# A change to a kernel

A Trainium2 kernel in Tile. Each change is traced through the code before it is run; then its result is given, and at the end why.

## The inputs

From the reference program:

~~~python
D_MODEL = 1024
BATCH = 1
SEQ = 1024
DEPTH = 1
CHUNK = 64
GLA_HEADS = 4
GLA_DK = 64
GLA_DV = 128
GLA_GATE_RANK = 16
GLA_TAU = 16.0
ATT_HEADS = 8
ATT_DH = 64
IDX_HEADS = 8
IDX_DH = 32
TOPK_MAX = 256
Q_BLOCK = CHUNK
REL_BUCKETS = 32
REL_MAX_DIST = 128
N_GROUPS = 4
EXPERTS_PER_GROUP = 8
N_EXPERTS = N_GROUPS * EXPERTS_PER_GROUP
EXPERT_TOPK = 2
D_EXPERT = 128
EPS = 1e-6
GLA_QK_W = GLA_HEADS * GLA_DK
GLA_V_W = GLA_HEADS * GLA_DV
ATT_W = ATT_HEADS * ATT_DH
IDX_Q_W = IDX_HEADS * IDX_DH
SPLITS = (GLA_QK_W, GLA_QK_W, GLA_V_W, GLA_V_W, GLA_GATE_RANK, ATT_W, ATT_W, ATT_W, IDX_Q_W, IDX_DH, IDX_HEADS, D_MODEL, D_MODEL)
D_IN = 2 * GLA_QK_W + 2 * GLA_V_W + GLA_GATE_RANK + 3 * ATT_W + IDX_Q_W + IDX_DH + IDX_HEADS + 2 * D_MODEL
kernel_name = 'hybrid_gla_dsa_hmoe_block'
_drawn_inputs = setup_inputs
def setup_inputs(seed: int = 0) -> dict:
    key = jax.random.key(seed)
    ks = jax.random.split(key, 20)
    f32 = jnp.float32
    def nrm(k, shape, scale):
        return jax.random.normal(k, shape, f32) * scale
    def gain(k, shape):
        return 1.0 + 0.02 * jax.random.normal(k, shape, f32)
    L = DEPTH
    return {
        'x': nrm(ks[0], (BATCH, SEQ, D_MODEL), 1.0),
        'g_mix': gain(ks[1], (L, D_MODEL)),
        'w_in': nrm(ks[2], (L, D_MODEL, D_IN), D_MODEL ** -0.5),
        'w_alpha2': nrm(ks[3], (L, GLA_GATE_RANK, GLA_QK_W), GLA_GATE_RANK ** -0.5),
        'b_alpha': nrm(ks[4], (L, GLA_QK_W), 0.1),
        'g_gla': gain(ks[5], (L, GLA_DV)),
        'w_br_gla': nrm(ks[6], (L, GLA_V_W, D_MODEL), GLA_V_W ** -0.5),
        'g_q': gain(ks[7], (L, ATT_DH)),
        'g_k': gain(ks[8], (L, ATT_DH)),
        'rel_bias': nrm(ks[9], (REL_BUCKETS, ATT_HEADS), 0.3),
        'w_br_att': nrm(ks[10], (L, ATT_W, D_MODEL), ATT_W ** -0.5),
        'w_out': nrm(ks[11], (L, D_MODEL, D_MODEL), D_MODEL ** -0.5),
        'g_ffn': gain(ks[12], (L, D_MODEL)),
        'w_rg': nrm(ks[13], (L, D_MODEL, N_GROUPS), D_MODEL ** -0.5),
        'b_rg': nrm(ks[14], (L, N_GROUPS), 0.01),
        'w_re': nrm(ks[15], (L, D_MODEL, N_EXPERTS), D_MODEL ** -0.5),
        'b_re': nrm(ks[16], (L, N_EXPERTS), 0.01),
        'w_gate': nrm(ks[17], (L, N_EXPERTS, D_MODEL, D_EXPERT), D_MODEL ** -0.5),
        'w_up': nrm(ks[18], (L, N_EXPERTS, D_MODEL, D_EXPERT), D_MODEL ** -0.5),
        'w_down': nrm(ks[19], (L, N_EXPERTS, D_EXPERT, D_MODEL), D_EXPERT ** -0.5),
    }
def setup_inputs(seed=0):
    import zlib
    import numpy as np
    out = dict(_drawn_inputs(seed))
    spreads = {}
    factors = {'g_gla': 2.875, 'g_q': 8.0, 'g_k': 8.0, 'b_rg': 10.686, 'b_re': 3.551, 'rel_bias': 3.717}
    for name, (base, spread) in spreads.items():
        noise = np.random.default_rng([zlib.crc32(name.encode()), seed]).standard_normal(out[name].shape)
        drawn = base * np.exp(spread * noise) if base else spread * noise
        out[name] = jnp.asarray(drawn.astype(out[name].dtype))
    for name, factor in factors.items():
        out[name] = (out[name] * factor).astype(out[name].dtype)
    return out
~~~

## The kernel

This version passes the check below. Parts that the changes do not touch are left out, as marked.

~~~python
import math
from contextlib import ExitStack
import numpy as np
import concourse.bass as bass
import concourse.tile as tile
from concourse import mybir
from concourse.bass import ds
from concourse._compat import with_exitstack
F32 = mybir.dt.float32
F32R = mybir.dt.float32r
BF16 = mybir.dt.bfloat16
I32 = mybir.dt.int32
AF = mybir.ActivationFunctionType
ALU = mybir.AluOpType
AX = mybir.AxisListType
PSUM = bass.MemoryType.PSUM
DRAM = bass.MemoryType.DRAM
SCHED = mybir.DependencyInfo(mybir.DependencyClass.NoSync, mybir.DependencyReason.SCHED_ONLY)
SYNC = mybir.DependencyInfo(mybir.DependencyClass.Sync, mybir.DependencyReason.SCHED_ONLY)
P = 128
G_KB, Q1_KB, TOP_KB = 92, 64, 51.5
T = 1024
D = 1024
NT = T // P
KT = D // P
H = 8
EPS = 1e-6
NEG = -1e30
SENT = -3.0e38
R = 96
OOB = 1 << 20
NE = 32
NB = 10
SLOTS = (NB + 1) * R
C_QA, C_KA, C_VA, C_RA, C_ALR = 0, 256, 512, 1024, 1536
C_QB, C_KB, C_VB, C_QI, C_GA, C_GB = 1552, 2064, 2576, 3088, 3384, 4408
def _bucket(rel):
    n = np.abs(rel)
    nf = np.maximum(n, 1).astype(np.float32)
    large = 8 + (np.log(nf / np.float32(8)) / np.float32(math.log(16.0)) * np.float32(8)).astype(np.int32)
    large = np.minimum(large, 15)
    return np.where(rel > 0, 16, 0) + np.where(n < 8, n, large)
_COLS = [("ident", P), ("suf", P), ("lt", P), ("ones", P), ("cmask", P), ("ind2", 2), ("iota_e", NE),
         ("tok", NT), ("tie8", 8), ("tie4", 4), ("thr", NB), ("pid", 1)]
_OFF = {}
# ... lines 46 to 49 left out
C_W = _o
def _constants():
    c = np.zeros((P, C_W), np.float32)
    p = np.arange(P)
    def put(name, v):
        o, w = _OFF[name]
        c[:, o:o + w] = v
# ... lines 57 to 72 left out
    oh[:, 512 + NE * NB:] = np.tile(np.arange(NB) + 1, NE)[None, :]
# ... lines 74 to 79 left out
def block_kernel(ctx, tc, x, g_mix, w_in, w_alpha2, b_alpha, g_gla, w_br_gla, g_q, g_k, rel_bias, w_br_att,
# ... lines 81 to 84 left out
    w_in, w_br_gla, w_br_att, w_out = w_in[0], w_br_gla[0], w_br_att[0], w_out[0]
    w_gate, w_up, w_down = w_gate[0], w_up[0], w_down[0]
    sb = ctx.enter_context(tc.tile_pool(name="sb", bufs=1))
    psA = ctx.enter_context(tc.tile_pool(name="psA", bufs=2, space=PSUM))
    psB = ctx.enter_context(tc.tile_pool(name="psB", bufs=3, space=PSUM))
    psC = ctx.enter_context(tc.tile_pool(name="psC", bufs=1, space=PSUM))
    drp = ctx.enter_context(tc.tile_pool(name="drp", bufs=1, space=DRAM))
    G = sb.tile([P, G_KB * 256], F32, name="G")
    q1s = ctx.enter_context(ExitStack())
    Q1 = q1s.enter_context(tc.tile_pool(name="q1", bufs=1, reuse_waits="tile")).tile([P, Q1_KB * 256], F32R, name="Q1")
    def V(kb, n, dt=F32):
        o = int(kb * 256)
        assert o + n <= G_KB * 256
        a = G[:, o:o + n]
        return a if dt is F32 else a.bitcast(dt)
    def Q(kb, n):
        return Q1[:, int(kb * 256):int(kb * 256) + n]
    phase = ctx.enter_context(ExitStack())
    def new_phase(name):
        phase.close()
        return phase.enter_context(tc.tile_pool(name=name, bufs=1, reuse_waits="tile"))
    def dump(name, ap):
        if name in dbg:
            nc.sync.dma_start(dbg[name], ap)
    def bankA(name):
        return psA.tile([P, 2, 512], F32, tag="A", name=name)
    def bankB(name):
        return psB.tile([P, 512], F32, tag="B", name=name)
    def bankC(name):
        return psC.tile([P, 512], F32, tag="C", name=name)
    def f(ap):
        return ap.bitcast(F32)
    cc = V(0, C_W)
    nc.sync.dma_start(cc, cst)
    def C(name):
        o, w = _OFF[name]
        return cc[:, o:o + w]
    ident = C("ident")
    co = [C_W]
    def small(n, dt=F32):
        o = co[0]
        co[0] += n
        assert co[0] <= 12 * 256, co[0]
        a = G[:, o:o + n]
        return a if dt is F32 else a.bitcast(dt)
    sm_i = {}
    def ring(name, n, bufs):
        if name not in sm_i:
            sm_i[name] = [[small(n) for _ in range(bufs)], 0]
        r = sm_i[name]
        r[1] += 1
        return r[0][(r[1] - 1) % bufs]
# ... lines 137 to 140 left out
    MAGIC = 0x5F3759DF
    def rsqrt(dst, ss, n, w):
        v, t, r = (ring(f"{k}_{w}", w, 2) for k in ("nv", "nt", "nr"))
        nc.vector.tensor_scalar(v, ss, 1.0 / n, EPS, op0=ALU.mult, op1=ALU.add)
        nc.vector.tensor_scalar(r.bitcast(I32), v.bitcast(I32), 1, None, op0=ALU.logical_shift_right)
        nc.vector.tensor_scalar(r.bitcast(I32), r.bitcast(I32), -1.0, float(MAGIC), op0=ALU.mult, op1=ALU.add)
        for k in range(3):
            nc.vector.tensor_mul(t, r, r)
            nc.vector.scalar_tensor_tensor(t, t, -0.5, v, op0=ALU.mult, op1=ALU.mult)
            nc.vector.scalar_tensor_tensor(dst if k == 2 else r, t, 1.5, r, op0=ALU.add, op1=ALU.mult)
    nc.scalar.preload_act_table_set("natural_log_exp_and_others")
    def rstd_of(dst, ss, n):
        nc.scalar.activation(dst, ss, AF.Ln, scale=1.0 / n, bias=epsc)
        nc.scalar.activation(dst, dst, AF.Exp, scale=-0.5)
    Q2t = new_phase("top1").tile([P, 32 * 256], F32R, name="Q2")
    side = ctx.enter_context(ExitStack())
    def new_side(name):
        side.close()
        return side.enter_context(tc.tile_pool(name=name, bufs=1, side="right", reuse_waits="tile"))
    def Q2(kb, n):
        return Q2t[:, int(kb * 256):int(kb * 256) + n]
    hnh = Q(0, 8192).rearrange("p (k t) -> p k t", k=KT)
    hnl = Q(32, 8192).rearrange("p (k t) -> p k t", k=KT)
    gmix = V(81, 1024)
    nc.sync.dma_start(gmix, g_mix.to_broadcast([P, D]))
    def wchunk(raw, hi, lo, kt, n, parts, eng=None):
        r3, hi, lo = (t.rearrange("p (k c) -> p k c", k=kt) for t in (raw, hi, lo))
        c0 = 0
        for src, w in parts:
            nc.sync.dma_start(r3[:, :, c0:c0 + w], src.rearrange("(k p) c -> p k c", p=P))
            c0 += w
        nc.scalar.activation(hi, r3, AF.Copy)
        (eng or nc.vector).tensor_sub(lo, r3, f(hi))
        return hi, lo
    def mm3(o, kt, lh, ll, rh, rl):
        seq = []
        for k in range(kt):
            seq += [(lh(k), rh(k)), (lh(k), rl(k)), (ll(k), rh(k))]
        for i, (a, b) in enumerate(seq):
            nc.tensor.matmul(o, a, b, start=(i == 0), stop=(i == len(seq) - 1))
    def tcproj(o, i, wh, wl, c0, n):
        s = slice(i * P, (i + 1) * P)
        mm3(o, KT, lambda k: hnh[:, k, s], lambda k: hnl[:, k, s],
            lambda k: wh[:, k, c0:c0 + n], lambda k: wl[:, k, c0:c0 + n])
    wslot = [0]
    def next_w(kt, n, parts):
        b = 16 * (wslot[0] % 2)
        wslot[0] += 1
        eng = nc.gpsimd if wslot[0] > 8 else None
        return wchunk(V(29, kt * n), Q2(b, kt * n), Q2(b + 8, kt * n), kt, n, parts, eng)
    IW = 312
    s1 = new_side("side1")
    KL = 5
    rawi, wih = (t.rearrange("p (k c) -> p k c", k=KT) for t in (V(29, KT * IW), Q2(0, KT * IW)))
    wils = [t.rearrange("p (k c) -> p k c", c=IW) for t in (Q2(9.75, KL * IW), s1.tile([P, (KT - KL) * IW], F32R, name="wil")[:, :])]
# ... lines 196 to 213 left out
    kist = s1.tile([P, 1024], F32R, name="kist")[:, :]
    qst = [s1.tile([P, 1024], F32R, name=f"qs{j}") for j in range(2)]
# ... lines 216 to 220 left out
        ts_ = slice(i * P, (i + 1) * P)
# ... lines 222 to 226 left out
        rs = ring("rs", 1, 2)
        rstd_of(rs, ss, D)
        nc.vector.scalar_tensor_tensor(xs, xt, rs, gmix, op0=ALU.mult, op1=ALU.mult)
        pt = bankA(f"xT{i}")
# ... lines 231 to 235 left out
        pp = bankB(f"pidx{i}")
# ... lines 237 to 256 left out
        la = V(89, 256)
        nc.scalar.activation(la, pz[:, :256], AF.Abs)
        nc.scalar.activation(la, la, AF.Exp, scale=-1.0)
        nc.scalar.activation(la, la, AF.Ln, bias=onec)
# ... lines 261 to 275 left out
    for i in range(2, NT):
        W = (i + 1) * P
# ... lines 278 to 285 left out
        nc.vector.tensor_sub(qs[64:], pq[64:], f(qs[64:]))
        npc = 1 if W <= 512 else 2
        wp = W // npc
        scv = sc[i].rearrange("p (a w) -> p a w", a=npc)
        for h in range(H):
            pS = bankA(f"pS{i}_{h}")
            for a in range(npc):
                nc.tensor.matmul(pS[:, a, :wp], qs[:, h, :], kist[:, a * wp:(a + 1) * wp], start=True, stop=True)
            rl = V(81 + 4 * (nrl % 2), W).rearrange("p (a w) -> p a w", a=npc)
            nrl += 1
            nc.scalar.activation(rl, pS[:, :npc, :wp], AF.Relu)
            if h == 0:
                nc.vector.tensor_scalar(scv, rl, wisc[:, i, 0:1], None, op0=ALU.mult)
            else:
                nc.vector.scalar_tensor_tensor(scv, rl, wisc[:, i, h:h + 1], scv, op0=ALU.mult, op1=ALU.add)
        nc.gpsimd.memset(sc[i][:64, W - 64:], NEG)
        dump(f"sc{i}", sc[i])
    if stop == "idx":
        return
    wh, wl = next_w(KT, 256, [(w_in[:, C_KA:C_KA + 256], 256)])
    for i in range(NT):
        pp = bankB(f"pk{i}")
        tcproj(pp[:, :256], i, wh, wl, 0, 256)
        nc.vector.tensor_mul(Et[:, i, :], pp[:, :256], Et[:, i, :])
    wh, wl = next_w(KT, 256, [(w_in[:, C_QA:C_QA + 256], 256)])
    for a in range(2):
        for th in range(2):
            pp = bankB(f"pqa{a}{th}")
            cs, t2 = slice(a * P, (a + 1) * P), slice(th * 512, th * 512 + 512)
            mm3(pp, KT, lambda k: wh[:, k, cs], lambda k: wl[:, k, cs], lambda k: hnh[:, k, t2], lambda k: hnl[:, k, t2])
            nc.scalar.activation(qT[:, a, t2], pp, AF.Copy, scale=0.125)
    vo = V(39, 4096).rearrange("p (i c) -> p i c", i=NT)
    for a in range(2):
        wh, wl = next_w(KT, 256, [(w_in[:, C_VA + 256 * a:C_VA + 256 * a + 256], 256)])
        for i in range(NT):
            pp = bankB(f"pv{a}{i}")
            tcproj(pp[:, :256], i, wh, wl, 0, 256)
            nc.scalar.activation(vo[:, i, a * 256:(a + 1) * 256], pp[:, :256], AF.Copy)
    sprev = V(55, 256)
    nc.gpsimd.memset(sprev, 0.0)
    for i in range(NT):
        if i % 4 == 0:
            oss = ring("oss", 16, 2).rearrange("p (i h) -> p i h", i=4)
        po = bankA(f"po{i}")
        pov = po[:, :, :256].rearrange("p b (a d) -> p a b d", a=2)
        for s in range(2):
            c = 2 * i + s
            r64 = slice(64 * s, 64 * s + 64)
            pu = bankC(f"pu{c}")
            for h in range(4):
                a, hh = divmod(h, 2)
                nc.tensor.matmul(pu[64 * hh:64 * hh + 64, a * P:(a + 1) * P], Et[r64, i, h * 64:(h + 1) * 64],
                                 vo[r64, i, h * P:(h + 1) * P], start=True, stop=True)
            sn = V(55 + 1 + (c % 3), 256)
            for a in range(2):
                nc.vector.scalar_tensor_tensor(sn[:, a * P:(a + 1) * P], sprev[:, a * P:(a + 1) * P],
                                               dec[:, a, c:c + 1], pu[:, a * P:(a + 1) * P], op0=ALU.mult, op1=ALU.add)
            sprev = sn
            for h in range(4):
                a, hh = divmod(h, 2)
                d64 = slice(64 * hh, 64 * hh + 64)
                nc.tensor.matmul(po[r64, hh, a * P:(a + 1) * P], qT[d64, a, c * 64:(c + 1) * 64],
                                 sn[d64, a * P:(a + 1) * P], start=True, stop=True)
        jk = V(81 + 2 * (i % 2), 512)
        nc.scalar.activation(jk.rearrange("p (a b d) -> p a b d", a=2, b=2), pov, AF.Square)
        nc.scalar.activation(vo[:, i, :].rearrange("p (a b d) -> p a b d", a=2, b=2), pov, AF.Copy)
        nc.vector.tensor_reduce(oss[:, i % 4, :], jk.rearrange("p (h d) -> p h d", h=4), axis=AX.X, op=ALU.add)
        if i % 4 == 3:
            rs = ring("rs16", 16, 2)
            rsqrt(rs, oss.rearrange("p i h -> p (i h)"), 128, 16)
            v4 = vo[:, i - 3:i + 1, :].rearrange("p i (h d) -> p (i h) d", h=4)
            nc.vector.tensor_mul(v4, v4, rs[:, :, None].to_broadcast([P, 16, P]))
    oTd = drp.tile([512, T], F32, name="oTd")
    nr = 0
    for a in range(2):
        wh, wl = next_w(KT, 256, [(w_in[:, C_RA + 256 * a:C_RA + 256 * a + 256], 256)])
        for i in range(NT):
            pp = bankB(f"pra{a}{i}")
            tcproj(pp[:, :256], i, wh, wl, 0, 256)
            th = V(85 + nr % 2, 256)
            t2 = V(87 + nr % 2, 256)
            nr += 1
            nc.scalar.activation(th, pp[:, :256], AF.Tanh, scale=0.5)
            nc.vector.scalar_tensor_tensor(t2, th, 1.0, pp[:, :256], op0=ALU.add, op1=ALU.mult)
            vv = vo[:, i, a * 256:(a + 1) * 256]
            nc.vector.tensor_mul(vv, vv, t2)
            if a == 1:
                pt = bankC(f"poT{i}").rearrange("p (h t) -> p h t", h=4)
                for h in range(4):
                    nc.tensor.transpose(pt[:, h, :], vo[:, i, h * P:(h + 1) * P], ident)
                ot = V(59 + 2 * (i % 2), 512).rearrange("p (h t) -> p h t", h=4)
                nc.scalar.activation(ot, pt, AF.Copy, scale=ggl)
                nc.sync.dma_start(oTd.rearrange("(h d) t -> d h t", h=4)[:, :, i * P:(i + 1) * P], ot)
    dump("oT", oTd.rearrange("(h d) t -> d h t", h=4))
    if stop == "gla":
        return
    rb = small(8)
    nc.sync.dma_start(rb[:32], rel_bias)
    ohs = V(89, 384)
    nc.sync.dma_start(ohs[:32], onehot[:32, :384])
    pl = bankC("plut")
    nc.tensor.matmul(pl[:8, :384], rb[:32, :8], ohs[:32, :384], start=True, stop=True)
    lut = V(90.5, 384)
    nc.vector.tensor_copy(lut[:8], pl[:8, :384])
    lutd = drp.tile([8, 384], F32, name="lutd")
    nc.sync.dma_start(lutd, lut[:8])
    s2 = new_side("side2")
    Tb = s2.tile([P, 2048], F32, name="Tb").rearrange("p (h s) -> p h s", h=H)
    rb2 = s2.tile([P, 1024], F32, name="rbc")[:, :]
    rbct = [rb2[:, :512], rb2[:, 512:]]
    PT3 = s2.tile([P, 1024], F32, name="PT3")[:, :]
    sm0 = [s2.tile([P, P], F32, name=f"sm0{j}")[:, :] for j in range(6)]
    la = lutd[:, :]
    flip = sm0[0]
    bandt = [rb2, PT3]
    nc.sync.dma_start(flip, onehot[:, 384:512])
    for j in range(2):
        nc.sync.dma_start(bandt[j].rearrange("p (h s) -> p h s", h=4),
                          bass.AP(tensor=la.tensor, offset=la.offset + 4 * 384 * j, ap=[[1, P], [384, 4], [1, 256]]))
    for j in range(4):
        pf = bankB(f"pflip{j}")
        nc.tensor.matmul(pf, flip, bandt[j // 2][:, 512 * (j % 2):512 * (j % 2) + 512], start=True, stop=True)
        nc.scalar.activation(Tb[:, 2 * j:2 * j + 2, :], pf.rearrange("p (h s) -> p h s", h=2), AF.Copy)
    nc.vector.tensor_tensor(Tb[:, :, P:], Tb[:, :, P:], C("cmask")[:, None, :].to_broadcast([P, H, P]), op=ALU.add)
    dump("Tb", Tb)
    gd = [drp.tile([D, T], F32, name=f"gd{g}") for g in range(2)]
    ng = 0
    for g, c0 in ((0, C_GA), (1, C_GB)):
        for c4 in range(4):
            wh, wl = next_w(KT, 256, [(w_in[:, c0 + 256 * c4:c0 + 256 * c4 + 256], 256)])
            for a in range(2):
                pg = bankA(f"pg{g}{c4}{a}")
                cs = slice(a * P, (a + 1) * P)
                for th in range(2):
                    t2 = slice(th * 512, th * 512 + 512)
                    mm3(pg[:, th, :], KT, lambda k: wh[:, k, cs], lambda k: wl[:, k, cs],
                        lambda k: hnh[:, k, t2], lambda k: hnl[:, k, t2])
                tg = V((81, 85, 59)[ng % 3], 1024)
                ng += 1
                nc.scalar.activation(tg, pg.rearrange("p a b -> p (a b)"), AF.Tanh, scale=0.5)
                nc.sync.dma_start(gd[g][(2 * c4 + a) * P:(2 * c4 + a + 1) * P, :], tg)
    kf = V(55, 4096).rearrange("p (i c) -> p i c", i=NT)
    qf = V(71, 4096).rearrange("p (i c) -> p i c", i=NT)
    vf = V(39, 4096).rearrange("p (i c) -> p i c", i=NT)
    kst = Q(0, 8192).rearrange("p (h t) -> p h t", h=H)
    qhh, qlo = ([hnl[:, :, (2 * j + m) * P:(2 * j + m + 1) * P] for j in range(2)] +
                [Q(32 + 8 * j + 4 * m, 1024).rearrange("p (h t) -> p h t", h=H) for j in range(2)] * 3 for m in range(2))
    PTt = [V(29, 1024), V(33, 1024), V(87, 1024), PT3]
    atf = kf.rearrange("p i (a t) -> p i a t", a=4)
    lohi = (slice(0, 64), slice(64, P))
    def prep(i):
        ts_ = slice(i * P, (i + 1) * P)
        for src, g8, isk in ((kf, gk8, True), (qf, gq8, False)):
            pk = bankB(f"p{'k' if isk else 'q'}T{i}").rearrange("p (a t) -> p a t", a=4)
            for a in range(4):
                nc.tensor.transpose(pk[:, a, :], src[:, i, a * P:(a + 1) * P], ident)
            for j, r in enumerate(lohi):
                if isk:
                    hi, hi2, lo = kst[:64, j::2, ts_], None, kst[64:, j::2, ts_]
                else:
                    hi, hi2, lo = qhh[i][:64, j::2, :], qhh[i][64:, j::2, :], qlo[i][:64, j::2, :]
                nc.scalar.activation(hi, pk[r], AF.Copy, scale=g8[r])
                if hi2 is not None:
                    nc.scalar.activation(hi2, pk[r], AF.Copy, scale=g8[r])
                nc.vector.scalar_tensor_tensor(lo, pk[r], g8[:64], f(hi), op0=ALU.mult, op1=ALU.subtract)
    cnt = {"sm": 0, "sm0": 0, "band": 0, "pt": 0}
    def nxt(name, tiles):
        cnt[name] += 1
        return tiles[(cnt[name] - 1) % len(tiles)]
    rs8s, sms, pavs = {}, {}, {}
    def logits(i, h):
        W = (i + 1) * P
        nb = min(W, 256)
        n1 = W - nb
        pieces = {640: [(0, 0, 384), (1, 384, 256)]}.get(W, [(0, 0, min(W, 512))] + ([(1, 512, W - 512)] if W > 512 else []))
        band = Tb[:, h, 256 - nb:]
        if i >= 2:
            band = nxt("band", bands)
            nc.gpsimd.tensor_tensor(band, Tb[:, h, :], sc[i][:, n1:], op=ALU.add)
        pS = bankA(f"pL{i}_{h}")
        for (b, n0, n) in pieces:
            nc.tensor.matmul(pS[:, b, :n], qhh[i][:, h, :], kst[:, h, n0:n0 + n], start=True, stop=False)
            nc.tensor.matmul(pS[:, b, :n], qlo[i][:64, h, :], kst[:64, h, n0:n0 + n], start=False, stop=True)
        sf = pS.rearrange("p a b -> p (a b)")
        sm = nxt("sm", smt) if i else nxt("sm0", sm0)
        sms[i, h] = sm
        nm = ring("nm", 2, 4)
        b0 = 512 if W == 640 else n1
        if n1:
            nc.vector.tensor_tensor_reduce(out=sm[:, :n1], in0=sf[:, :n1], in1=sc[i][:, :n1], scale=-1.0, scalar=bigc,
                                           op0=ALU.add, op1=ALU.min, accum_out=nm[:, 0:1])
        nc.vector.tensor_tensor_reduce(out=sm[:, n1:W], in0=sf[:, b0:b0 + nb], in1=band, scale=-1.0,
                                       scalar=nm[:, 0:1] if n1 else bigc, op0=ALU.add, op1=ALU.min,
                                       accum_out=nm[:, 1:2])
        if i not in rs8s:
            rs8s[i] = ring("rs8", 8, 2)
        nc.scalar.activation(sm[:, :W], sm[:, :W], AF.Exp, scale=-1.0, bias=nm[:, 1:2], accum_out=rs8s[i][:, h:h + 1])
    def ptrans(i, h):
        PT = nxt("pt", PTt).rearrange("p (b t) -> p b t", b=8)
        sm = sms.pop((i, h))
        for b0 in range(0, i + 1, 4):
            n = min(4, i + 1 - b0)
            pt = bankB(f"pPT{i}_{h}_{b0}").rearrange("p (b t) -> p b t", b=4)
            for b in range(n):
                nc.tensor.transpose(pt[:, b, :], sm[:, (b0 + b) * P:(b0 + b + 1) * P], ident)
            if (b0 // 4 + h) % 2:
                nc.scalar.activation(PT[:, b0:b0 + n, :], pt[:, :n, :], AF.Copy)
            else:
                nc.vector.tensor_copy(PT[:, b0:b0 + n, :], pt[:, :n, :])
        return PT
    def values(i, hp, PTs):
        if hp == 0:
            pavs[i] = bankC(f"pav{i}").rearrange("p (a t) -> p a t", a=4)
        for b in range(i + 1):
            for hh in range(2):
                h = 2 * hp + hh
                nc.tensor.matmul(pavs[i][64 * hh:64 * hh + 64, hp, :], vf[:, b, h * 64:(h + 1) * 64], PTs[hh][:, b, :],
                                 start=(b == 0), stop=(b == i))
        if hp < 3:
            return
        at = atf[:, i]
        nc.scalar.activation(at, pavs[i], AF.Copy)
        rec = ring("rec8", 8, 2)
        nc.vector.reciprocal(rec, rs8s[i])
        rbc = rbct[i % 2]
        nc.vector.tensor_copy(rbc.rearrange("p (h d) -> p h d", h=H), rec[:, :, None].to_broadcast([P, H, 64]))
        prb = bankB(f"prb{i}").rearrange("p (a t) -> p a t", a=4)
        for a in range(4):
            nc.tensor.transpose(prb[:, a, :], rbc[:, a * P:(a + 1) * P], ident)
        nc.vector.tensor_mul(at, at, prb)
    pairs = [(i, hp) for i in range(NT) for hp in range(4)]
    steps = 0
    def step():
        nonlocal steps
        i, hp = pairs[steps]
        steps += 1
        PTs = []
        for hh in range(2):
            if steps < len(pairs):
                i2, hp2 = pairs[steps]
                logits(i2, 2 * hp2 + hh)
            PTs.append(ptrans(i, 2 * hp + hh))
        values(i, hp, PTs)
        if hp == 1 and 1 <= i < NT - 1:
            prep(i + 1)
    def start(j):
        if j in (2, 4):
            prep(j // 2 - 1)
        if j == 5:
            logits(0, 0)
            logits(0, 1)
        if j in (6, 7):
            step()
    nj = 0
    for dst, c0, isv in ((kf, C_KB, False), (qf, C_QB, False), (vf, C_VB, True)):
        for a in range(2):
            wh, wl = next_w(KT, 256, [(w_in[:, c0 + 256 * a:c0 + 256 * a + 256], 256)])
            for i in range(NT):
                pp = bankB(f"pqkv{c0}_{a}_{i}")
                tcproj(pp[:, :256], i, wh, wl, 0, 256)
                dd = dst[:, i, a * 256:(a + 1) * 256]
                if isv:
                    nc.scalar.activation(dd, pp[:, :256], AF.Copy)
                    if a == 1:
                        start(i)
                    continue
                if i == 0:
                    qss = ring("qss", 32, 2).rearrange("p (i h) -> p i h", i=NT)
                nc.scalar.activation(dd, pp[:, :256], AF.Copy)
                for h in range(4):
                    jk = V(87 + nj % 4, 64)
                    nj += 1
                    nc.scalar.activation(jk, dd[:, 64 * h:64 * h + 64], AF.Square, accum_out=qss[:, i, h:h + 1])
            if not isv:
                rs = ring("rs32", 32, 2)
                rsqrt(rs, qss.rearrange("p i h -> p (i h)"), 64, 32)
                d4 = dst[:, :, a * 256:(a + 1) * 256].rearrange("p i (h d) -> p i h d", h=4)
                nc.vector.tensor_mul(d4, d4, rs.rearrange("p (i h) -> p i h", i=NT)[:, :, :, None].to_broadcast([P, NT, 4, 64]))
    dump("qf", qf)
    dump("kf", kf)
    dump("vf", vf)
    for i in range(2, NT):
        for r in range(32):
            m8 = ring("m8", 8, 2)
            nc.vector.max(out=m8, in_=sc[i])
            nc.vector.match_replace(out=sc[i], in_to_replace=m8, in_values=sc[i], imm_value=SENT)
        nc.vector.tensor_scalar(sc[i], sc[i], SENT, NEG, op0=ALU.not_equal, op1=ALU.mult)
        dump(f"mk{i}", sc[i])
    if stop == "sel":
        return
    p3 = new_phase("top2")
    smt = [p3.tile([P, 1024], F32, name=f"sm{j}")[:, :] for j in range(6)]
    bands = [p3.tile([P, 256], F32, name=f"band{j}")[:, :] for j in range(8)]
    while steps < len(pairs):
        step()
    for i in range(NT):
        dump(f"at{i}", atf[:, i])
    if stop == "att":
        return
    side.close()
    p4 = new_phase("top3")
    wbt = [p4.tile([P, 2048], F32R, name=f"wb{j}") for j in range(2)]
    atht = p4.tile([P, 4096], F32R, name="ath")
    atlt = p4.tile([P, 4096], F32R, name="atl")
    oTh, oTl, ath, atl = (t.rearrange("p (h t) -> p h t", h=4) for t in (Q(48, 4096), Q(0, 4096), atht, atlt))
    for h in range(4):
        o4 = V(71 + 4 * h, 1024)
        nc.sync.dma_start(o4, oTd[h * P:(h + 1) * P, :])
        nc.scalar.activation(oTh[:, h, :], o4, AF.Copy)
        nc.vector.tensor_sub(oTl[:, h, :], o4, f(oTh[:, h, :]))
    woh, wol = ([Q(o, 4096).rearrange("p (k c) -> p k c", k=KT) for o in oo] for oo in ((16, 0), (32, 48)))
    mxt = [V(76 + 4 * i if i < 4 else 44 + 4 * i, 1024).rearrange("p (k t) -> p k t", k=KT) for i in range(NT)]
    mxhalf = [V(o, 4096).rearrange("p (i k t) -> p i k t", i=4, k=KT) for o in (76, 60)]
    nw = 0
    ngt = 0
    ntm = 0
    for g in range(2):
        bh, bl, wsrc = ((oTh, oTl, w_br_gla), (ath, atl, w_br_att))[g]
        for c4 in range(4):
            wh, wl = wchunk(V(12 + 4 * (nw % 2), 1024), wbt[nw % 2][:, :1024], wbt[nw % 2][:, 1024:], 4, 256, [(wsrc[:, 256 * c4:256 * c4 + 256], 256)])
            nw += 1
            if nw == 1:
                for i in range(NT):
                    ts_ = slice(i * P, (i + 1) * P)
                    nc.scalar.activation(ath[:, :, ts_], atf[:, i], AF.Copy)
                    nc.vector.tensor_sub(atl[:, :, ts_], atf[:, i], f(ath[:, :, ts_]))
            for a in range(2):
                ct = 2 * c4 + a
                cs = slice(a * P, (a + 1) * P)
                tg = V((20, 29, 33)[ngt % 3], 1024)
                ngt += 1
                nc.sync.dma_start(tg, gd[g][ct * P:(ct + 1) * P, :])
                for th in range(2):
                    t2 = slice(th * 512, th * 512 + 512)
                    pp = bankB(f"py{g}{ct}{th}")
                    mm3(pp, 4, lambda k: wh[:, k, cs], lambda k: wl[:, k, cs], lambda k: bh[:, k, t2], lambda k: bl[:, k, t2])
                    m = mxhalf[th][:, :, ct, :]
                    pp4, tg4 = (t.rearrange("p (i t) -> p i t", i=4) for t in (pp[:, :], tg[:, t2]))
                    if g == 0:
                        nc.vector.scalar_tensor_tensor(m, tg4, 1.0, pp4, op0=ALU.add, op1=ALU.mult)
                    else:
                        tm = V(24.5 + 2 * (ntm % 2), 512).rearrange("p (i t) -> p i t", i=4)
                        ntm += 1
                        nc.vector.scalar_tensor_tensor(tm, tg4, 1.0, pp4, op0=ALU.add, op1=ALU.mult)
                        nc.gpsimd.tensor_add(m, m, tm)
            if g == 1:
                hf, cs = c4 // 2, slice(256 * (c4 % 2), 256 * (c4 % 2) + 256)
                raw = V((37, 45)[c4 % 2], 2048).rearrange("p (k c) -> p k c", k=KT)
                nc.sync.dma_start(raw, w_out[:, 256 * c4:256 * c4 + 256].rearrange("(k p) c -> p k c", p=P))
                nc.scalar.activation(woh[hf][:, :, cs], raw, AF.Copy)
                nc.vector.tensor_sub(wol[hf][:, :, cs], raw, f(woh[hf][:, :, cs]))
    phase.close()
    xp = ctx.enter_context(tc.tile_pool(name="xp", bufs=1, side="right", reuse_waits="tile"))
    raws = [(t[:, :2048], t[:, 2048:]) for t in [xp.tile([P, 3072], F32, name="rawx")]]
    p5s = ctx.enter_context(ExitStack())
    p5 = p5s.enter_context(tc.tile_pool(name="top4", bufs=1, side="right", reuse_waits="tile"))
    mh, ml = ([p5.tile([P, 1024], F32R, name=f"{n}{j}").rearrange("p (k t) -> p k t", k=KT) for j in range(2)] for n in ("mh", "ml"))
    x1t = [p5.tile([P, 1024], F32, name=f"x1{j}")[:, :] for j in range(3)]
    h2t = [V(53, 1024), p5.tile([P, 1024], F32, name="h2b")[:, :]]
    hTt = p5.tile([P, 1024], F32, name="hT")
    tab = drp.tile([SLOTS * NE, 2], I32, name="tab")
# ... lines 647 to 655 left out
    nc.sync.dma_start(wr[:, :, 4:36], w_re[0].rearrange("(k p) c -> p k c", p=P))
    nc.sync.dma_start(br[:, 0:4], b_rg.to_broadcast([P, 4]))
    nc.sync.dma_start(br[:, 4:36], b_re.to_broadcast([P, 32]))
    gT = small(KT)
    nc.sync.dma_start(gT, g_ffn.rearrange("a (k p) -> p (a k)", p=P))
    nc.vector.tensor_mul(wr, wr, gT[:, :, None].to_broadcast([P, KT, 36]))
    lg = V(22.05, NT * 36).rearrange("p (i c) -> p i c", i=NT)
    nc.sync.dma_start(gffn, g_ffn.to_broadcast([P, D]))
    h2d = drp.tile([T, D], F32, name="h2d")
    moe = Moe(nc, tc, V, C, bankA, bankB, bankC, drp, h2d, out, lg, tab, onehot, w_gate, w_up, w_down, ident, raws)
    def split_mix(i):
        nc.scalar.activation(mh[i % 2], mxt[i], AF.Copy)
        nc.vector.tensor_sub(ml[i % 2], mxt[i], f(mh[i % 2]))
        nc.sync.dma_start(x1t[i % 3], x[i * P:(i + 1) * P, :])
    pws = {}
    def project(i, hf):
        if hf == 0:
            pws[i] = bankA(f"pw{i}")
        mm3(pws[i][:, hf, :], KT, lambda k: mh[i % 2][:, k, :], lambda k: ml[i % 2][:, k, :],
            lambda k: woh[hf][:, k, :], lambda k: wol[hf][:, k, :])
    def norm_route(i):
        ts_ = slice(i * P, (i + 1) * P)
        x1, h2 = x1t[i % 3], h2t[i % 2]
        hT = hTt.rearrange("p (k t) -> p k t", k=KT)
        plg = bankC(f"plg{i}")
        ss = ring("ss2", 2, 2)
        pw = pws.pop(i)
        for hf in range(2):
            xh = x1[:, 512 * hf:512 * hf + 512]
            if hf:
                nc.vector.scalar_tensor_tensor(xh, pw[:, hf, :], 0.5, xh, op0=ALU.mult, op1=ALU.add)
            pt = bankB(f"ph{i}{hf}").rearrange("p (b t) -> p b t", b=4)
            for k in range(4):
                nc.tensor.transpose(pt[:, k, :], xh[:, k * P:(k + 1) * P], ident)
            nc.scalar.activation(hT[:, 4 * hf:4 * hf + 4, :], pt, AF.Copy)
            for k in range(4 * hf, 4 * hf + 4):
                q = nc.tensor.matmul(plg[:, :36], hT[:, k, :], wr[:, k, :], start=(k == 0), stop=(k == KT - 1))
            nc.scalar.activation(h2[:, 512 * hf:512 * hf + 512], xh, AF.Square, accum_out=ss[:, hf:hf + 1])
        moe.logits_mm = q
        nc.gpsimd.dma_start(out[ts_, :], x1)
        dump(f"x1_{i}", x1)
        rs = ring("rs", 1, 2)
        nc.vector.tensor_add(ss[:, 0:1], ss[:, 0:1], ss[:, 1:2])
        rsqrt(rs, ss[:, 0:1], D, 1)
        nc.vector.scalar_tensor_tensor(lg[:, i, :], plg[:, :36], rs, br, op0=ALU.mult, op1=ALU.add)
        def rows(late=None):
            q = nc.vector.scalar_tensor_tensor(h2, x1, rs, gffn, op0=ALU.mult, op1=ALU.mult)
            if late:
                after(q, late)
            nc.gpsimd.dma_start(h2d[ts_, :], h2)
        return rows
    def after(late, early):
        tc.add_manual_dep(late.ins, early.ins.name, SCHED, reason="order of issue")
    split_mix(0)
    for i in range(NT):
# ... lines 711 to 713 left out
        if i in (3, 6):
            moe.raws.append((V(76, 2048), V(84, 1024)) if i == 3 else (V(60, 2048), V(88, 1024)))
            moe.load(len(moe.raws) - 1)
        if i:
            norm_route(i - 1)()
        xh = x1t[i % 3][:, :512]
        nc.vector.scalar_tensor_tensor(xh, pws[i][:, 0, :], 0.5, xh, op0=ALU.mult, op1=ALU.add)
        project(i, 1)
        if i and i % 2 == 0:
# ... lines 723 to 725 left out
    vp = phase.enter_context(tc.tile_pool(name="vp", bufs=1, reuse_waits="tile"))
# ... lines 727 to 734 left out
    vp2 = p5s.enter_context(tc.tile_pool(name="vp2", bufs=1, side="right", reuse_waits="tile"))
# ... lines 736 to 739 left out
class Moe:
    def __init__(self, nc, tc, V, C, bankA, bankB, bankC, drp, h2d, out, lg, tab, onehot, w_gate, w_up, w_down, ident, raws):
        for k, v in list(locals().items()):
            if k != "self":
# ... lines 744 to 756 left out
    def keep(self, m):
        a = self.V(self.ko / 256, m)
        self.ko += m
        assert self.ko <= 20.75 * 256
        return a
    def load(self, j, wg=None, wu=None, wd=None, late=None):
# ... lines 763 to 769 left out
        if late:
            self.tc.add_manual_dep(q.ins, late.ins.name, SYNC, reason="the tokens' rows come first")
# ... lines 772 to 774 left out
    def route(self, i0, i1, early=None):
        nc, C, V = self.nc, self.C, self.V
# ... lines 777 to 780 left out
        def big(*shape):
            m = int(np.prod(shape))
            a = V(bo[0] / 256, m)
            bo[0] += m
            assert bo[0] <= end
            if len(shape) == 1:
                return a
            names = "abcd"[:len(shape)]
            return a.rearrange(f"p ({' '.join(names)}) -> p {' '.join(names)}",
                               **{names[j]: shape[j] for j in range(len(shape))})
        def bc(ap, shape):
            return ap.to_broadcast(shape)
        lg = self.lg[:, i0:i1, :]
        gl, el = lg[:, :, 0:4], lg[:, :, 4:36].rearrange("p i (g e) -> p i g e", g=4)
        tt = big(n)
        def first_max(dst, src, tie, w, m):
            nc.vector.tensor_reduce(m, src, axis=AX.X, op=ALU.max)
            nc.vector.tensor_tensor(dst, src, bc(m[:, :, None], [P, n, w]), op=ALU.is_equal)
            nc.vector.tensor_mul(dst, dst, bc(tie[:, None, :], [P, n, w]))
            nc.vector.tensor_reduce(tt, dst, axis=AX.X, op=ALU.max)
            nc.vector.tensor_tensor(dst, dst, bc(tt[:, :, None], [P, n, w]), op=ALU.is_equal)
# ... lines 802 to 810 left out
        s1, s2 = big(n, 4, 8), big(n, 4, 8)
# ... lines 812 to 818 left out
        pp = self.bankC(f"prank{i0}")
        for i in range(n):
            s = slice(i * NE, (i + 1) * NE)
            q = nc.tensor.matmul(pp[:, s], C("lt"), cnf[:, i, :], start=True, stop=False)
            if early:
                self.tc.add_manual_dep(q.ins, early.ins.name, SCHED, reason="order of issue")
            nc.tensor.matmul(pp[:, s], C("ones"), self.cum[:, i0 + i, :], start=False, stop=True)
        ex, gs, dd, w12 = big(n, 4), big(n), big(n), big(2, n)
# ... lines 827 to 831 left out
        nc.vector.scalar_tensor_tensor(gs, dd, 1.0, gs, op0=ALU.add, op1=ALU.mult)
# ... lines 833 to 856 left out
    def finish_routing(self, dump):
        nc, C, V, tab = self.nc, self.C, self.V, self.tab
# ... lines 859 to 863 left out
        def big(m):
            o[0] += m
            assert o[0] <= 18.5 * 256
            return V(o[0] / 256 - m / 256, m)
# ... lines 868 to 885 left out
        lstd = self.drp.tile([P, 4], I32, name="lstd")
# ... lines 887 to 890 left out
    def begin(self, vp):
        n0 = len(self.raws)
        self.raws += [(t[:, :2048], t[:, 2048:]) for t in [vp.tile([P, 3072], F32, name=f"raw{j}") for j in range(3)]]
        for j in range(n0, len(self.raws)):
            self.load(j)
        self.XG = [vp.tile([P, 1024], F32, name=f"xg{j}")[:, :] for j in range(4)]
        for t in self.XG:
            self.nc.gpsimd.memset(t, 0.0)
    def run(self, vp, stop):
        nc, tc, V, ident = self.nc, self.tc, self.V, self.ident
        NR, XG = len(self.raws), self.XG
        AC = [V(o, 1024) for o in (68, 72, 53, 12)][:4]
        HD = [V(57 + 1.5 * j, 384) for j in range(2)]
        WG, XT = ([[vp.tile([P, m], F32R, name=f"{nm}{j}{q}")[:, :] for q in "hl"] for j in range(2)]
                  for nm, m in (("wg", 2048), ("xt", KT * R)))
        def split(j, raw, late=False):
            hi, lo = WG[j % 2]
            for n in range(2):
                s = slice(1024 * n, 1024 * n + 1024)
                nc.scalar.activation(hi[:, s], raw[0][:, s], AF.Copy)
                q = nc.vector.tensor_sub(lo[:, s], raw[0][:, s], hi[:, s].bitcast(F32))
                if late:
                    tc.add_manual_dep(q.ins, self.routed.ins.name, SCHED, reason="routing first")
        def mm3(o, pairs):
            seq = [q for (lh, ll), (rh, rl) in pairs for q in ((lh, rh), (lh, rl), (ll, rh))]
            for i, (a, b) in enumerate(seq):
                nc.tensor.matmul(o, a, b, start=(i == 0), stop=(i == len(seq) - 1))
        done = {}
        def gather_x(j, idx):
            return nc.gpsimd.indirect_dma_start(out=XG[j % 4][:R], out_offset=None, in_=self.h2d,
                                         in_offset=bass.IndirectOffsetOnAxis(ap=idx, axis=0),
                                         bounds_check=T - 1, oob_is_err=False)
        def xpose(j):
            pt = self.bankA(f"pxg{j}").rearrange("p a (b t) -> p (a b) t", b=4)
            xg = XG[j % 4]
            for k in range(KT):
                nc.tensor.transpose(pt[:, k, :R], xg[:R, k * P:(k + 1) * P], ident[:R, :R])
            xh, xl = (t.rearrange("p (k t) -> p k t", k=KT) for t in XT[j % 2])
            nc.scalar.activation(xh, pt[:, :, :R], AF.Copy)
            nc.vector.tensor_sub(xl, pt[:, :, :R], xh.bitcast(F32))
        def gate_up(j):
            w = [t.rearrange("p (k c) -> p k c", k=KT) for t in WG[j % 2]]
            x = [t.rearrange("p (k t) -> p k t", k=KT) for t in XT[j % 2]]
            pg = self.bankB(f"pgu{j}")
            mm3(pg[:R, :256], [([t[:, k, :] for t in x], [t[:, k, :] for t in w]) for k in range(KT)])
            th, hd = HD[j % 2][:, 0:P], HD[j % 2][:, P:2 * P]
            nc.scalar.activation(th[:R], pg[:R, :P], AF.Tanh, scale=0.5)
            nc.vector.scalar_tensor_tensor(hd[:R], th[:R], 1.0, pg[:R, :P], op0=ALU.add, op1=ALU.mult)
            nc.vector.tensor_mul(hd[:R], hd[:R], pg[:R, P:256])
        def hid_T(j):
            hd, hT = HD[j % 2][:, P:2 * P], HD[j % 2][:, 2 * P:3 * P]
            ph = self.bankC(f"phd{j}")
            nc.tensor.transpose(ph[:, :R], hd[:R], ident[:R, :R])
            nc.scalar.activation(hT[:, :R], ph[:, :R], AF.Copy)
        def down(j, raw, wgt):
            hT = HD[j % 2][:, 2 * P:3 * P]
            for half in range(2):
                py = self.bankB(f"py{j}{half}")
                s = slice(512 * half, 512 * half + 512)
                nc.tensor.matmul(py[:R], hT[:, :R], raw[1][:, s], start=True, stop=True)
                av = AC[j % 4][:R, s]
                if half:
                    nc.scalar.activation(av, py[:R], AF.Copy, scale=wgt)
                else:
                    nc.vector.tensor_scalar(av, py[:R], wgt, None, op0=ALU.mult)
        def scatter(j, idx):
            return nc.gpsimd.indirect_dma_start(out=self.out, out_offset=bass.IndirectOffsetOnAxis(ap=idx, axis=0),
                                                in_=AC[j % 4][:R], in_offset=None, bounds_check=T - 1, oob_is_err=False,
                                                compute_op=ALU.add)
        def apart(a, g):
            for q in range(4):
                if q != g:
                    for b in done.get(q, []):
                        tc.declare_no_dep(a.ins, b.ins, reason="tokens of another group")
            done.setdefault(g, []).append(a)
# ... lines 966 to 1009 left out
_INS = ['x', 'g_mix', 'w_in', 'w_alpha2', 'b_alpha', 'g_gla', 'w_br_gla', 'g_q', 'g_k', 'rel_bias', 'w_br_att', 'w_out',
        'g_ffn', 'w_rg', 'b_rg', 'w_re', 'b_re', 'w_gate', 'w_up', 'w_down']
_OUTS = [((1, 1024, 1024), 'float32')]
def kernel(**inputs):
# ... lines 1014 to 1021 left out
    for name, a in feeds:
        arrays[f"in_{name}_dram"] = a
        args.append(nc.dram_tensor(f"in_{name}_dram", a.shape, _mybir.dt.from_np(a.dtype), kind="ExternalInput").ap())
    for i, (shape, dtype) in enumerate(_OUTS):
        dt = _mybir.dt.from_np(np.dtype(dtype))
        args.append(nc.dram_tensor(f"out_{i}_dram", shape, dt, kind="ExternalOutput").ap())
# ... lines 1028 to 1033 left out
~~~

## The check

Each version is built for the chip and then run in the instruction-level simulator with its race detector on. The run must end, and the outputs must be finite and agree with the reference within bounds. A version can fail by a data race, a semaphore race, a deadlock, NaN or inf, wrong values, a read of memory that it has not written, or a refusal by the build. The simulator fills memory that was never written with NaN and refuses most reads of bytes that still belong to an earlier tile. Tile gives a tile its slot at its first write; tiles of one tag take their slots in the order in which the code first writes them, while other ready work may be reordered; a deadlock over slots is found when the kernel is built.

## Change 1, to the kernel above

~~~diff
--- before.py
+++ after.py
@@ -393,25 +393,26 @@
     Tb = s2.tile([P, 2048], F32, name="Tb").rearrange("p (h s) -> p h s", h=H)
     rb2 = s2.tile([P, 1024], F32, name="rbc")[:, :]
     rbct = [rb2[:, :512], rb2[:, 512:]]
-    PT3 = s2.tile([P, 1024], F32, name="PT3")[:, :]
-    sm0 = [s2.tile([P, P], F32, name=f"sm0{j}")[:, :] for j in range(6)]
-    la = lutd[:, :]
-    flip = sm0[0]
-    bandt = [rb2, PT3]
-    nc.sync.dma_start(flip, onehot[:, 384:512])
-    for j in range(2):
-        nc.sync.dma_start(bandt[j].rearrange("p (h s) -> p h s", h=4),
-                          bass.AP(tensor=la.tensor, offset=la.offset + 4 * 384 * j, ap=[[1, P], [384, 4], [1, 256]]))
-    for j in range(4):
-        pf = bankB(f"pflip{j}")
-        nc.tensor.matmul(pf, flip, bandt[j // 2][:, 512 * (j % 2):512 * (j % 2) + 512], start=True, stop=True)
-        nc.scalar.activation(Tb[:, 2 * j:2 * j + 2, :], pf.rearrange("p (h s) -> p h s", h=2), AF.Copy)
-    nc.vector.tensor_tensor(Tb[:, :, P:], Tb[:, :, P:], C("cmask")[:, None, :].to_broadcast([P, H, P]), op=ALU.add)
-    dump("Tb", Tb)
+    sm7 = s2.tile([P, 7 * 256], F32, name="sm7")[:, :]
+    sm0 = bands = [sm7[:, 256 * j:256 * j + 256] for j in range(7)]
     gd = [drp.tile([D, T], F32, name=f"gd{g}") for g in range(2)]
     ng = 0
     for g, c0 in ((0, C_GA), (1, C_GB)):
         for c4 in range(4):
+            if (g, c4) == (0, 2):
+                la = lutd[:, :]
+                flip = sm7[:, 1024:1152]
+                bandt = [rb2, sm7[:, :1024]]
+                nc.sync.dma_start(flip, onehot[:, 384:512])
+                for j in range(2):
+                    nc.sync.dma_start(bandt[j].rearrange("p (h s) -> p h s", h=4),
+                                      bass.AP(tensor=la.tensor, offset=la.offset + 4 * 384 * j, ap=[[1, P], [384, 4], [1, 256]]))
+                for j in range(4):
+                    pf = bankB(f"pflip{j}")
+                    nc.tensor.matmul(pf, flip, bandt[j // 2][:, 512 * (j % 2):512 * (j % 2) + 512], start=True, stop=True)
+                    nc.scalar.activation(Tb[:, 2 * j:2 * j + 2, :], pf.rearrange("p (h s) -> p h s", h=2), AF.Copy)
+                nc.vector.tensor_tensor(Tb[:, :, P:], Tb[:, :, P:], C("cmask")[:, None, :].to_broadcast([P, H, P]), op=ALU.add)
+                dump("Tb", Tb)
             wh, wl = next_w(KT, 256, [(w_in[:, c0 + 256 * c4:c0 + 256 * c4 + 256], 256)])
             for a in range(2):
                 pg = bankA(f"pg{g}{c4}{a}")
@@ -428,9 +429,8 @@
     qf = V(71, 4096).rearrange("p (i c) -> p i c", i=NT)
     vf = V(39, 4096).rearrange("p (i c) -> p i c", i=NT)
     kst = Q(0, 8192).rearrange("p (h t) -> p h t", h=H)
-    qhh, qlo = ([hnl[:, :, (2 * j + m) * P:(2 * j + m + 1) * P] for j in range(2)] +
-                [Q(32 + 8 * j + 4 * m, 1024).rearrange("p (h t) -> p h t", h=H) for j in range(2)] * 3 for m in range(2))
-    PTt = [V(29, 1024), V(33, 1024), V(87, 1024), PT3]
+    qhh, qlo = ([hnl[:, :, (2 * j + m) * P:(2 * j + m + 1) * P] for j in range(2)] * 4 for m in range(2))
+    PTt = [V(29, 1024), V(33, 1024), V(87, 1024)]
     atf = kf.rearrange("p i (a t) -> p i a t", a=4)
     lohi = (slice(0, 64), slice(64, P))
     def prep(i):
@@ -467,7 +467,7 @@
             nc.tensor.matmul(pS[:, b, :n], qhh[i][:, h, :], kst[:, h, n0:n0 + n], start=True, stop=False)
             nc.tensor.matmul(pS[:, b, :n], qlo[i][:64, h, :], kst[:64, h, n0:n0 + n], start=False, stop=True)
         sf = pS.rearrange("p a b -> p (a b)")
-        sm = nxt("sm", smt) if i else nxt("sm0", sm0)
+        sm = nxt("sm", smt) if i > 1 else nxt("sm0", sm0)
         sms[i, h] = sm
         nm = ring("nm", 2, 4)
         b0 = 512 if W == 640 else n1
@@ -528,27 +528,14 @@
         values(i, hp, PTs)
         if hp == 1 and 1 <= i < NT - 1:
             prep(i + 1)
-    def start(j):
-        if j in (2, 4):
-            prep(j // 2 - 1)
-        if j == 5:
-            logits(0, 0)
-            logits(0, 1)
-        if j in (6, 7):
-            step()
     nj = 0
-    for dst, c0, isv in ((kf, C_KB, False), (qf, C_QB, False), (vf, C_VB, True)):
+    for dst, c0 in ((kf, C_KB), (qf, C_QB)):
         for a in range(2):
             wh, wl = next_w(KT, 256, [(w_in[:, c0 + 256 * a:c0 + 256 * a + 256], 256)])
             for i in range(NT):
                 pp = bankB(f"pqkv{c0}_{a}_{i}")
                 tcproj(pp[:, :256], i, wh, wl, 0, 256)
                 dd = dst[:, i, a * 256:(a + 1) * 256]
-                if isv:
-                    nc.scalar.activation(dd, pp[:, :256], AF.Copy)
-                    if a == 1:
-                        start(i)
-                    continue
                 if i == 0:
                     qss = ring("qss", 32, 2).rearrange("p (i h) -> p i h", i=NT)
                 nc.scalar.activation(dd, pp[:, :256], AF.Copy)
@@ -556,11 +543,22 @@
                     jk = V(87 + nj % 4, 64)
                     nj += 1
                     nc.scalar.activation(jk, dd[:, 64 * h:64 * h + 64], AF.Square, accum_out=qss[:, i, h:h + 1])
-            if not isv:
-                rs = ring("rs32", 32, 2)
-                rsqrt(rs, qss.rearrange("p i h -> p (i h)"), 64, 32)
-                d4 = dst[:, :, a * 256:(a + 1) * 256].rearrange("p i (h d) -> p i h d", h=4)
-                nc.vector.tensor_mul(d4, d4, rs.rearrange("p (i h) -> p i h", i=NT)[:, :, :, None].to_broadcast([P, NT, 4, 64]))
+            rs = ring("rs32", 32, 2)
+            rsqrt(rs, qss.rearrange("p i h -> p (i h)"), 64, 32)
+            d4 = dst[:, :, a * 256:(a + 1) * 256].rearrange("p i (h d) -> p i h d", h=4)
+            nc.vector.tensor_mul(d4, d4, rs.rearrange("p (i h) -> p i h", i=NT)[:, :, :, None].to_broadcast([P, NT, 4, 64]))
+    wv = [next_w(KT, 256, [(w_in[:, C_VB + 256 * a:C_VB + 256 * a + 256], 256)]) for a in range(2)]
+    for m, (a, i) in enumerate((a, 2 * g + j) for g in range(4) for a in range(2) for j in range(2)):
+        pp = bankB(f"pv{i}_{a}")
+        tcproj(pp[:, :256], i, *wv[a], 0, 256)
+        nc.scalar.activation(vf[:, i, a * 256:(a + 1) * 256], pp[:, :256], AF.Copy)
+        if m in (4, 7):
+            prep(m // 5)
+        if m == 7:
+            logits(0, 0)
+            logits(0, 1)
+        if 9 <= m:
+            step()
     dump("qf", qf)
     dump("kf", kf)
     dump("vf", vf)
@@ -575,7 +573,7 @@
         return
     p3 = new_phase("top2")
     smt = [p3.tile([P, 1024], F32, name=f"sm{j}")[:, :] for j in range(6)]
-    bands = [p3.tile([P, 256], F32, name=f"band{j}")[:, :] for j in range(8)]
+    PTt += [p3.tile([P, 1024], F32, name=f"PT{j}")[:, :] for j in range(2)]
     while steps < len(pairs):
         step()
     for i in range(NT):
@@ -587,12 +585,13 @@
     wbt = [p4.tile([P, 2048], F32R, name=f"wb{j}") for j in range(2)]
     atht = p4.tile([P, 4096], F32R, name="ath")
     atlt = p4.tile([P, 4096], F32R, name="atl")
-    oTh, oTl, ath, atl = (t.rearrange("p (h t) -> p h t", h=4) for t in (Q(48, 4096), Q(0, 4096), atht, atlt))
+    oTh = hnl[:, :, 512:].rearrange("p (h a) t -> p h a t", a=2)
+    oTl, ath, atl = (t.rearrange("p (h a t) -> p h a t", h=4, a=2) for t in (Q(0, 4096), atht, atlt))
     for h in range(4):
-        o4 = V(71 + 4 * h, 1024)
-        nc.sync.dma_start(o4, oTd[h * P:(h + 1) * P, :])
-        nc.scalar.activation(oTh[:, h, :], o4, AF.Copy)
-        nc.vector.tensor_sub(oTl[:, h, :], o4, f(oTh[:, h, :]))
+        o4 = V(71 + 4 * h, 1024).rearrange("p (a t) -> p a t", a=2)
+        nc.sync.dma_start(o4, oTd[h * P:(h + 1) * P, :].rearrange("d (a t) -> d a t", a=2))
+        nc.scalar.activation(oTh[:, h], o4, AF.Copy)
+        nc.vector.tensor_sub(oTl[:, h], o4, f(oTh[:, h]))
     woh, wol = ([Q(o, 4096).rearrange("p (k c) -> p k c", k=KT) for o in oo] for oo in ((16, 0), (32, 48)))
     mxt = [V(76 + 4 * i if i < 4 else 44 + 4 * i, 1024).rearrange("p (k t) -> p k t", k=KT) for i in range(NT)]
     mxhalf = [V(o, 4096).rearrange("p (i k t) -> p i k t", i=4, k=KT) for o in (76, 60)]
@@ -606,9 +605,9 @@
             nw += 1
             if nw == 1:
                 for i in range(NT):
-                    ts_ = slice(i * P, (i + 1) * P)
-                    nc.scalar.activation(ath[:, :, ts_], atf[:, i], AF.Copy)
-                    nc.vector.tensor_sub(atl[:, :, ts_], atf[:, i], f(ath[:, :, ts_]))
+                    th, ts_ = i // 4, slice(i % 4 * P, i % 4 * P + P)
+                    nc.scalar.activation(ath[:, :, th, ts_], atf[:, i], AF.Copy)
+                    nc.vector.tensor_sub(atl[:, :, th, ts_], atf[:, i], f(ath[:, :, th, ts_]))
             for a in range(2):
                 ct = 2 * c4 + a
                 cs = slice(a * P, (a + 1) * P)
@@ -618,7 +617,7 @@
                 for th in range(2):
                     t2 = slice(th * 512, th * 512 + 512)
                     pp = bankB(f"py{g}{ct}{th}")
-                    mm3(pp, 4, lambda k: wh[:, k, cs], lambda k: wl[:, k, cs], lambda k: bh[:, k, t2], lambda k: bl[:, k, t2])
+                    mm3(pp, 4, lambda k: wh[:, k, cs], lambda k: wl[:, k, cs], lambda k: bh[:, k, th, :], lambda k: bl[:, k, th, :])
                     m = mxhalf[th][:, :, ct, :]
                     pp4, tg4 = (t.rearrange("p (i t) -> p i t", i=4) for t in (pp[:, :], tg[:, t2]))
                     if g == 0:
~~~

### Trace

1. The diff, hunk by hunk.
 - side2: `PT3` and six `sm0` tiles of [P,128] become one tile `sm7` [P,1792]. `sm0 = bands` is one list of seven 256-wide slices of it. The flip and band loads and the `Tb` build move into the gate loop at (g,c4)=(0,2), with `flip` and half of `bandt` inside `sm7`.
 - `qhh`, `qlo`: all four blocks now lie in `hnl`, alternating over i%2. `PTt` loses `PT3`.
 - `logits`: `sm` comes from `sm0` for i of 0 and 1, from `smt` for i>1.
 - `start` is removed; the V projection has its own loop over m, with both weight chunks live in `wv`.
 - top2: `bands` tiles are removed and two PT tiles are added to `PTt`.
 - top3: `oTh` moves to `hnl[:, :, 512:]`; `oTl`, `ath`, `atl` take an (h a t) shape, and `mm3` indexes `[:, k, th, :]`.

2. Space. side2 was 8+4+4+6×0.5 = 19 KiB; now 8+4+7 = 19 KiB. top2 was 24+8 = 32 KiB; now 24+2×4 = 32 KiB. No growth.

3. Moved `Tb` build. `lutd` is written earlier by `nc.sync.dma_start(lutd, lut[:8])`. `flip` is columns 1024 to 1151 of `sm7`, the second band block columns 0 to 1023, so they do not overlap. All four `pf` matmuls use fp32 operands as before, and `pf` comes from `bankB`. First reader of `Tb` is `logits(0, 0)`, traced well after (0,2). The later writes of `sm0` follow those matmuls in trace order, and Tile derives the semaphores. Closed.

4. The V loop. The generator gives (a,i): m=0 (0,0), 1 (0,1), 2 (1,0), 3 (1,1), 4 (0,2), 5 (0,3), 6 (1,2), 7 (1,3), 8 (0,4), up to 15 (1,7). `next_w` flips b between 0 and 16, so the two `wv` entries occupy different halves of Q2. They share the raw V(29,2048), which is consumed by each split before the next load in trace order.
 Does `prep` destroy something still to be projected? `prep(0)` at m=4 writes `kst` columns 0:128 (that is `hnh` tile 0) and `hnl` columns 0:256 (tiles 0 and 1). Their last projection is m=3. `prep(1)` at m=7 writes `hnh` tile 1 and `hnl` columns 256:512 (tiles 2 and 3), last read by m=7's `tcproj`, traced before it. Steps run at m=9..15: (0,0) to (0,3), (1,0), (1,1), (1,2). `prep(2)` is called at step (1,1), m=14, and writes `hnh` tile 2 and `hnl` columns 0:256; tile 2 was finished at m=6. The order of the generator closes it.

5. Values read before written? `values(0, ...)` begins at m=9 and reads `vf[:, 0]`, written at m=0 and 2. `values(1, ...)` reads tile 1, written by m=3. `smt` is defined after the loop. The last step in the loop, (1,2), looks ahead to `logits(1,6)` and `logits(1,7)`, which take `sm0`, so `smt` is not yet needed. Closed.

6. Two q buffers over i%2. `prep(i+1)` runs at step (i,1) and overwrites `qhh[i-1]`. `logits(i-1, 7)` was traced at step (i-1,2). Then `logits(i+1,0)` comes at step (i,3), after `prep(i+1)`. Closed.

7. `sm0` as its own ring, seven slices. Use number 8i+h takes slice (8i+h)%7. At most about four entries are live (two pairs), so within the ring the reuse is safe: `logits` of pair s+1 is written while pair s awaits `ptrans`.

8. Question: `bands` is the same list, but its counter `cnt["band"]` is separate and starts at 0. Is any `sm0` slice still live when the first band is taken?
 Step (1,2) traces `logits(1,6)` and `logits(1,7)`: uses 14 and 15, hence slices 14%7=0 and 15%7=1. `sms[1,6] = sm7[:, 0:256]` and `sms[1,7] = sm7[:, 256:512]`.
 The next step, pair (1,3), is the first in `while steps < len(pairs)`. Its loop, for hh=0, first calls `logits(2, 0)`, since `i2, hp2 = pairs[steps]` is (2,0). With i=2, `band = nxt("band", bands)` gives slice 0, and `nc.gpsimd.tensor_tensor(band, Tb[:, h, :], sc[i][:, n1:], op=ALU.add)` writes all 256 columns of `sm7[:, 0:256]`. Only then does `PTs.append(ptrans(1, 6))` transpose `sms.pop((1, 6))`, which is that slice. For hh=1, `logits(2, 1)` takes slice 1 and overwrites it before `ptrans(1, 7)`.
 Tile orders these accesses as traced: the band write waits for the exp, and the transposes read after the band. No race; the softmax rows of tile 1, heads 6 and 7 are lost.

9. What values result? By then `sc[2]` has passed `nc.vector.tensor_scalar(sc[i], sc[i], SENT, NEG, op0=ALU.not_equal, op1=ALU.mult)`, so an unselected column holds -1e30 and a selected one 0. With W=384 and 32×8 = 256 picks, 128 columns per row are unselected, and columns 128:384 feed the band. A row whose unselected columns all lie in 0:128 is unlikely for 128 rows, and rows below 64 have their last 64 columns set to NEG beforehand, among which the picks fall last. So the lower rows certainly hold entries near -1e30.
 `values(1, 3, PTs)` sums these times `vf`, giving about 1e30 to 1e31. `rec` scales by no less than about 1/256, since the exponentials over 256 keys are at most 1 each. So `atf[:, 1]` is near 1e28 or more, finite.

10. Onward. The branch product, gate and `w_out` keep that size, so x1 for tile 1 is near 1e28 or larger. `norm_route(1)` runs `nc.scalar.activation(h2[...], xh, AF.Square, accum_out=...)`: the square is about 1e56, past fp32's 3.4e38, so it is inf. In `rsqrt`, `v` is inf, the shifted start value is near 5e-20, and the products with `v` give inf or NaN. Then `lg`, `h2` and the routed rows are non-finite, well before the output is compared.

11. Remaining places. `PTt` has three entries in the V loop and five afterwards; `cnt["pt"]` modulo a changed length could repeat an entry soon. Step (1,2) ends with 14 uses, so the following indices are 14%5=4, 0, 1, 2, 3: the two of each pair differ, and each pair is consumed by `values` in its own step. Closed.
 `oTh` is [P, (k=8), 512] split to h=4, a=2, in `hnl` columns 512:1024; no q block lies there. `wol` at Q(32) and Q(48) is written only at g=1, after the g=0 products that read `oTh`, and `woh[1]` at Q(0) likewise after `oTl`. The slices `[:, k, th, :]` are 512 wide, matching `pp`. Closed.

12. Weighing. The one fault is the alias of `bands` and `sm0` at step (1,3), certain on every schedule. It is ordered, so not a race, and the memory is written, so not an uninitialised read. The build has no printed reason to object. Its corruption carries -1e30 masks into tile 1 and overflows at the Square; the forecast is inf or NaN, with merely wrong finite values the runner-up.

Verdict before the run: it produces NaN or inf (chance of passing: 4 in 100).

### Result

The version produced NaN or inf.

~~~text
NonfiniteError: dt.float32@x11_7183_set:[[1024, 128], [1, 512]]_acted has 65536 nonfinite elements, 100%
~~~

## Trying a fix

Step 8 found it. In the message, `x11` is `x1{j}` with j=1, which serves tile 1; 128 rows by 512 columns give its 65536 elements, one half entering `AF.Square`, as step 10 forecast. Bands must continue the `sm0` rotation, not restart it.

~~~diff
--- before.py
+++ after.py
@@ -461,5 +461,5 @@
         band = Tb[:, h, 256 - nb:]
         if i >= 2:
-            band = nxt("band", bands)
+            band = nxt("sm0", bands)
             nc.gpsimd.tensor_tensor(band, Tb[:, h, :], sc[i][:, n1:], op=ALU.add)
         pS = bankA(f"pL{i}_{h}")
~~~

All sixteen `sm0` uses precede the first band, so bands start at slice 16%7=2. Slices 2 and 3 are free, while heads 6 and 7 of tile 1 keep slices 0 and 1 until `ptrans`. Slice 0 returns as a band only five heads later, after both transposes. No space or instruction is added. The remaining risk is a second fault in the V loop or the moved `oTh` that the overflow hid; the q buffers and columns recount cleanly. Chance of passing: 90 in 100.

The patched version passed the check.

The pass confirms that one counter over the seven slices cures the fault in the simulator; the patched version was not run on a chip. No overlap and no part of the change is given up, and the key `"band"` is left unused. "Bands must continue the `sm0` rotation" is too strong: a first band at slice 3 would also miss slices 0 and 1. No run tested the moved `Tb` build, V loop or `oTh` alone.

## Why change 1 failed

The deciding rule comes from the code: a ring slice needs its last read traced before its next write, across all lists and counters that reach it. Tile keeps the traced order of conflicting accesses, so it preserves a wrong one. Before the change, tile 1's rows lay in `smt`, and separate tiles for `smt` and `bands` protected them. A chip given this order would lose the same rows.

The trace in hindsight. The forecast was right, and step 8 decided it.

The message does not print the values of x1, so their size near 1e28 in steps 9 and 10 stays an estimate, and the Square as the place of the overflow is likely, since what the suffix `_acted` stands for is not printed. Nor does the name `x11` single out tile 1: `x1t[i % 3]` gives the same buffer to tiles 4 and 7, and tile 1 is only the first of its users.

The pass of the patched version supports the closures of steps 3 to 7 and 11 in the simulator. No second fault showed.

To carry over. When two buffer rings are merged into one list but keep separate counters, list the slices still unread in one ring at each moment the other takes a slice, beginning with its first.
